# A change to a kernel

A Trainium2 kernel in raw Bass. Each change is traced through the code before it is run; then its result is given, and at the end why.

## The inputs

From the reference program:

~~~python
D_MODEL = 2048
BATCH = 1
SEQ = 256
DEPTH = 1
HEAD_DIM = 64
Q_BLOCK = 128
A_GROUPS = ((128, 1), (512, 4), (2048, 16))
A_HEADS_PER_GROUP = 4
A_HEADS = A_HEADS_PER_GROUP * len(A_GROUPS)
B_HEADS = 8
B_KV_HEADS = 2
B_WINDOW = 128
C_HEADS = 12
C_KV_HEADS = 2
CMP_BLOCK = 32
CMP_STRIDE = 16
CMP_HIDDEN = 256
SLC_BLOCK = 64
SLC_TOPK = 16
C_WINDOW = 512
N_BRANCHES = 3
D_FF = 5632
RMS_EPS = 1e-6
NEG_INF = -1e30
A_OUT = A_HEADS_PER_GROUP * HEAD_DIM
B_OUT = B_HEADS * HEAD_DIM
C_OUT = C_HEADS * HEAD_DIM
A_QKV_COLS = 3 * A_HEADS * HEAD_DIM
B_Q_COLS = B_HEADS * HEAD_DIM
B_KV_COLS = 2 * B_KV_HEADS * HEAD_DIM
C_Q_COLS = C_HEADS * HEAD_DIM
C_KV_COLS = 6 * C_KV_HEADS * HEAD_DIM
C_GATE_COLS = 3 * C_HEADS
GATE_COLS = N_BRANCHES * D_MODEL
IN_COLS = A_QKV_COLS + B_Q_COLS + B_KV_COLS + C_Q_COLS + C_KV_COLS + C_GATE_COLS + GATE_COLS
DEPTH_2 = 2
GRID_W = 64
D_MIX = D_MODEL
N_MIXERS = 4
D_GROUP = D_MIX // N_MIXERS
N_NA_HEADS = D_GROUP // HEAD_DIM
def setup_inputs(seed=0):
    out = dict(first_inputs(seed))
    for name, value in second_inputs(seed + 1).items():
        if name != "x":
            out[name + "_2"] = value
    return out
def setup_inputs(seed=0):
    import zlib
    import numpy as np
    out = dict(_drawn_inputs(seed))
    spreads = {}
    factors = {'qk_gain': 3.149,
     'sinks': 8.0,
     'cmp_pos': 8.0,
     'ffn2_norm': 2.83,
     'norm_g_2': 8.0,
     'b_ada_2': 7.006,
     'na_rel_bias_2': 8.0,
     'conv_b_2': 8.0,
     'conv_ln_g_2': 8.0,
     'conv_ln_b_2': 8.0,
     'final_g_2': 5.523}
    for name, (base, spread) in spreads.items():
        noise = np.random.default_rng([zlib.crc32(name.encode()), seed]).standard_normal(out[name].shape)
        drawn = base * np.exp(spread * noise) if base else spread * noise
        out[name] = __import__('jax').numpy.asarray(drawn.astype(out[name].dtype))
    for name, factor in factors.items():
        out[name] = (out[name] * factor).astype(out[name].dtype)
    return out
~~~

## The kernel

This version passes the check below. Parts that the changes do not touch are left out, as marked.

~~~python
from contextlib import ExitStack
from math import prod
import numpy as np
import concourse.bass as bass
from concourse import mybir
F32 = mybir.dt.float32
F32R = mybir.dt.float32r
ALU = mybir.AluOpType
ACT = mybir.ActivationFunctionType
AXX = mybir.AxisListType.X
P = 128
S = 256
TT = S // P
D = 2048
DC = D // P
FF = 5632
FC = FF // P
DH = 64
EPS = 1e-6
W2 = 2 * P
KC = 4
SLAB = KC * W2
RING = 4
SPLIT_FFN, SPLIT_MIX = 4, 3
WN, WK = 512, 2
DOWN = FC // WK
NCMP, CMP_STRIDE, CMP_END = 15, 16, 31
TAPS = 31
SHIFT = 16
SQUARE = 32
GU_GROUPS, DOWN_GROUPS = FF // WN, D // WN
GU_SLABS = 16 * GU_GROUPS
FFN_SLABS, FFN_GROUPS = GU_SLABS + DOWN * DOWN_GROUPS, GU_GROUPS + DOWN_GROUPS
PROJ, GATES, BRANCH, OUTG = 18, 24, 24, D // WN
# ... lines 35 to 37 left out
PIECE = 26
LAY_SLABS, LAY_GROUPS = 4 * PIECE + 4 + 8 * OUTG, PIECE + 4 + OUTG
S_F1, S_MIX = 0, FFN_SLABS
S_F2 = S_MIX + MIX_SLABS
S_LAY = [S_F2 + FFN_SLABS, S_F2 + FFN_SLABS + LAY_SLABS]
# ... lines 43 to 45 left out
G_LAY = [G_F2 + FFN_GROUPS, G_F2 + FFN_GROUPS + LAY_GROUPS]
G_END = G_LAY[1] + LAY_GROUPS
X_READY = [G_F1, G_MIX, G_F2, G_LAY[0], G_LAY[1], G_END]
# ... lines 49 to 55 left out
PAIR = bank_pairs()
ADA_GROUPS, ADA_LOADS = 12, 96
# ... lines 58 to 97 left out
BASE_END, MIX_END = CONST["eps"][1], CONST["cmask"][1]
# ... lines 99 to 119 left out
    half = DH // 2
# ... lines 121 to 151 left out
SCR = 2 * SLAB
AT = 2 * SLAB
SILU = AT + 2 * FC * S
# ... lines 155 to 159 left out
CRAW, CBLK, CHID = GT + 4096, GT + 4608, GT + 5568
# ... lines 161 to 168 left out
DIST = PT + sum(PW)
LQ, LV = 0, 16 * S
FX = LV + 2 * TT * 4 * P
LG = FX + 4 * S
CT = LG + 16 * S
UPAD = CT + 8 * S
UW = S + TAPS - 1
CY = UPAD + 4 * UW
NB = CY + 4 * S
LSQ = NB + 48 * DH
LT1, LT2 = LSQ + 1024, LSQ + 2048
LEB = LT2 + 1024
LPT = LEB + 2048
# ... lines 182 to 185 left out
LATE_AT = SILU
UN = max(DIST + MIX_END - BASE_END, ADA_ACC + 2 * WN)
LNX = LPT
# ... lines 189 to 191 left out
GATE_B, FINAL_B, DIAG, RES = 0, 8192, CT, CY
assert YRS + S <= LATE_AT and FINAL_B + D <= CT and DIAG + 2 * WN <= UPAD
# ... lines 194 to 199 stand in the diff
    def mark(self, *key):
        key = key[0] if len(key) == 1 else key
        self.n += 1
        self.marks[key] = self.n
        return self.handle, 1
    def after(self, *key):
        key = key[0] if len(key) == 1 else key
        return self.handle, self.marks[key] if self.final else 1
def build(nc, a, out, const, marks, final):
    ctx = ExitStack()
    with ctx:
        def sb(name, shape):
            return ctx.enter_context(nc.sbuf_tensor(name, shape, F32))
# ... lines 213 to 216 left out
        def signal(name):
            return Signal(sem(name), marks.setdefault(name, {}), final)
# ... lines 219 to 224 stand in the diff
        mod = sb("mod", [P, 2, 48])
        ascale = sb("ascale", [P, 2, DC])
        ssq = sb("ssq", [P, 2, TT, 4])
# ... lines 228 to 230 left out
        rstd = sb("rstd", [P, 6, TT])
        half_rstd = sb("half_rstd", [P, TT])
        rstd_b = sb("rstd_b", [P, S])
# ... lines 234 to 236 left out
        negmax = sb("negmax", [P, 2, 6])
        den = sb("den", [P, 2, 6])
        rden = sb("rden", [P, 2, 6])
# ... lines 240 to 246 stand in the diff
        h_plain = nc.alloc_sbuf_tensor_at("h_plain", [P, 2, DC, S], F32, offset=hx_at)
        def over(name, shape, dtype, at):
            return nc.alloc_sbuf_tensor_at(name, shape, dtype, offset=arena_at + 4 * at)
        ws = over("split_slabs", [P, SPLIT_FFN, 2, SLAB], F32R, 0)
        narrow_ws = over("narrow_split_slabs", [P, SPLIT_MIX, 2, SLAB], F32R, SHIFT)
        u_at = SHIFT + 3 * 2 * SLAB
        U = over("U", [P, UN], F32, u_at)
        ats = over("act_split", [P, 2, FC * S], F32R, u_at + AT - SHIFT)
        ada_split = over("ada_split", [P, 2, WN], F32R, u_at + ADA_ACC)
# ... lines 256 to 261 stand in the diff
        def u(start, *shape):
            v = U[0:shape[0], start:start + prod(shape[1:])]
            if len(shape) == 3:
                v = v.rearrange("p (a b) -> p a b", a=shape[1])
            if len(shape) == 4:
                v = v.rearrange("p (a b c) -> p a b c", a=shape[1], b=shape[2])
            return v
        def cst(name, rows=P):
            lo, hi = CONST[name]
            if hi <= BASE_END:
                return base[0:rows, lo:hi]
            at = DIST + lo - BASE_END if hi <= MIX_END else LATE_AT + lo - MIX_END
            return U[0:rows, at:at + hi - lo]
        def pcol(name, j=0, n=1):
            return par[:, PCOL[name] + j:PCOL[name] + j + n]
# ... lines 277 to 283 stand in the diff
        oT = u(OT, P, 4, S)
        probs_at = [u(EB, P, EW[0]), u(EB + EW[0], P, EW[1])]
        turned_at = [u(PT, P, PW[0]), u(PT + PW[0], P, PW[1])]
        lq, lv = u(LQ, P, 16, S), u(LV, P, 2 * TT, 4, P)
# ... lines 288 to 293 stand in the diff
            "ident_in", "const_in", "gain_in", "par_in", "mix_in", "late_in", "small_in", "final_in", "out_done"))
# ... lines 295 to 298 left out
        slab_done = sem("slab_done")
        evacuated = sem("evacuated")
        silu_done = sem("silu_done")
        hi_done, lo_pool, lo_vec = sem("hi_done"), sem("lo_pool"), sem("lo_vec")
# ... lines 303 to 306 left out
        block_turned = signal("block_turned")
        token_half, x_half, gained, h_rounded = (signal(n) for n in ("token_half", "x_half", "h_gained", "h_rounded"))
        h_ready, turned, squared, mean_done, root_done, rstd_ready, scaled, rounded = (signal(n) for n in (
            "h_ready", "x_turned", "squared", "mean_done", "root_done", "rstd_ready", "scaled", "rounded"))
        heads_ready, merged_ready = signal("heads_ready"), signal("merged_ready")
        pt_done = signal("params_transposed")
        pe_out = signal("small_products")
        pool_out = signal("masked_bias")
        act_out = signal("act_results")
        vec_out = signal("vector_results")
# ... lines 317 to 394 left out
        for n, parts in enumerate(slabs):
            _count[n % RING] += 16 * len(parts)
            loaded.append(_count[n % RING])
        out_slabs = {n for l in range(2) for n in range(S_LAY[l] + LAY_SLABS - 8 * OUTG, S_LAY[l] + LAY_SLABS)}
# ... lines 399 to 405 stand in the diff
        by_vector |= {S_LAY[l] + LAY_SLABS - 8 * OUTG + k for l in range(2) for k in (0, 1, 3)}
        nth, nth_pool, nth_vec, slot, before, _user, _k = {}, {}, {}, {}, {}, {}, 0
        last_branch = S_F2 - 8 * OUTG - 1
# ... lines 409 to 432 left out
        def slab_split(n):
            return (lo_vec, nth_vec[n]) if n in by_vector else (lo_pool, nth_pool[n])
        def released(n):
            return (slab_done, n + 1) if n in plain else slab_split(n)
        def slab_part(n, which, width=SLAB):
            return (ws if in_wide_ring(n) else narrow_ws)[:, slot[n], which, 0:width]
        def size(n):
            return sum(prod(dst.shape[1:]) * dst.shape[0] for dst, _ in slabs[n]) // P
        def acc(g):
            return ps[:, 2 * PAIR[g], :]
        def acc2(g):
            return ps[:, 2 * PAIR[g]:2 * PAIR[g] + 2, :]
# ... lines 445 to 451 stand in the diff
            return h_plain[:, 1, 4 * b + c, :] if by_blocks(r, b) else turn_bank(r, b, c // 2)[:, c % 2, :]
# ... lines 453 to 625 left out
        def _(pool):
            def rest(n):
                pool.wait_ge(hi_done, nth[n])
                nc.gpsimd.tensor_tensor(slab_part(n, 1, size(n)), stage[:, n % RING, 0:size(n)],
                                        slab_part(n, 0, size(n)).bitcast(F32), ALU.subtract).then_inc(lo_pool, 1)
            for n in range(S_END):
                if n == S_MIX + 8:
                    pool.wait_ge(slab_done, S_MIX)
                    pool.wait_ge(ada_red, ADA_GROUPS)
# ... lines 635 to 651 stand in the diff
                            pool.dma_start(bias_runs[p:p + 1], bias_row(l, p)).then_inc(bias_pool, 16)
                        pool.wait_ge(late_in, 16)
                        mask = cst("wmask").unsqueeze(1).unsqueeze(1).broadcast_to([P, 2, 6, DH])
                        pool.wait_ge(bias_sp, 8 * P * (l + 1))
                        pool.wait_ge(bias_pool, 8 * P * (l + 1))
                        for k in range(4):
                            nc.gpsimd.tensor_tensor(nbias[:, 2 * k:2 * k + 2], bias_windows(k), mask, ALU.add).then_inc(*pool_out.mark(l, k))
        @block.tensor
        def _(pe):
            mm = nc.tensor.matmul
            def transpose(dst, src):
                n = src.shape[0]
                return nc.tensor.transpose(dst, src, ident[0:n, 0:n])
            def split_passes(bank, n, moving, first, last, chunks=KC, width=W2, col0=0, outs=2):
# ... lines 666 to 674 left out
                for c in range(outs):
                    for kk in range(chunks):
                        at = col0 + c * P
                        ins = mm(bank[:, c * S:(c + 1) * S], w[1][:, kk, at:at + P], moving(kk, 0),
# ... lines 679 to 682 left out
            def product(g, n, outs=2, midway=None, na_head=None):
                pe.wait_ge(evacuated, g - 1)
                for k in range(4):
                    split_passes(acc(g), n + k, chunks_of(hx, k), k == 0, k == 3, outs=outs).then_inc(slab_done, 1)
                    if k == 1 and midway is not None:
# ... lines 688 to 693 stand in the diff
                    for c in range(2):
                        for kk in range(KC):
                            ins = mm(acc(g)[:, c * S:(c + 1) * S], w[:, kk, c * P:(c + 1) * P], hx[:, i, KC * k + kk, :],
                                     start=first and c == 0 and kk == 0, stop=last and c == 1 and kk == KC - 1)
# ... lines 698 to 704 stand in the diff
                def low(k):
# ... lines 706 to 728 stand in the diff
                for kk in range(WK):
                    for T in range(TT):
# ... lines 731 to 733 left out
                pe.wait_ge(*slab_split(n))
                for kk in range(WK):
                    for T in range(TT):
                        ins = mm(ps[:, 2 * pair + T, :], stationary(kk, 0)[:, T * P:(T + 1) * P], w[1][:, kk, :],
# ... lines 738 to 752 left out
            def turn_x(r, b):
                if r > 0 and b > 0:
                    pe.wait_ge(*h_ready.after(r, b - 1))
                if r == 0 and b > 1:
                    pe.wait_ge(*h_ready.after(r, b - 2))
                if r > 0:
                    pe.wait_ge(*(x_half.after(r) if b == 3 else (evacuated, X_READY[r] - 3 + b)))
                turn(r, b, x, 0)
                if r > 0 and b == 3:
                    pe.wait_ge(evacuated, X_READY[r])
                turn(r, b, x, 1).then_inc(*turned.mark(r, b))
            def turn(r, b, src, T):
                for c in range(4):
                    at = b * WN + c * P
                    last = transpose(turn_bank(r, b, c // 2)[:, c % 2, T * P:(T + 1) * P], src[:, T, at:at + P])
                return last
# ... lines 769 to 774 stand in the diff
                last.then_inc(*turned.mark(r, b))
            def ada_reduce(f, b):
                if f + b == 0:
                    pe.wait_ge(*act_out.after("ones"))
# ... lines 779 to 1033 left out
            for p in range(OUTG):
                pe.wait_ge(evacuated, g + p - 1)
                for q in range(8):
# ... lines 1037 to 1041 left out
                    else:
                        wide_passes(PAIR[g + p], n, merged_, q == 0, q == 7)
                    n += 1
# ... lines 1045 to 1052 stand in the diff
                        if p in (9, 15):
                            pe.wait_ge(*act_out.after("lv", l, p - 1))
# ... lines 1055 to 1058 left out
                        last.then_inc(*pe_out.mark("lvt", l, p))
                for p in range(PIECE):
                    if p in (10, 12, 14, 16):
                        na_scores(l, (p - 10) // 2)
                    if p in (18, 20, 22, 24):
                        if p == 18:
# ... lines 1065 to 1073 stand in the diff
                            pe.wait_ge(*act_out.after("lv", l, 9))
                        na_values(l, (p - 12) // 2)
# ... lines 1076 to 1128 left out
                for p, q0, q1 in OUT_ORDER:
                    if q0 == 0:
                        pe.wait_ge(evacuated, g + p - 1)
                    for q in range(q0, q1):
                        if p == 0 and q in (0, 4, 6):
                            pe.wait_ge(*h_ready.after("cat", l, {0: 0, 4: 1, 6: 2}[q]))
                        cat = lambda kk, i, q=q: hx[:, i, WK * q + kk, :]
                        if (p, q) == (OUTG - 1, 7):
                            last_passes(PAIR[g + p], n, cat, 4 + l)
# ... lines 1138 to 1143 stand in the diff
                                pe.wait_ge(*act_out.after("gate_b", l, p - 2))
                            mm(ps[:, 6 + p % 2, :], ones, u(DIAGS[p % 2], P, WN), start=True, stop=True
                               ).then_inc(*pe_out.mark("gate_b", l, p))
        @block.scalar
        def _(act):
            fn = nc.scalar.activation
            def chained(ins, *key):
                ins.then_inc(*act_out.mark(*key))
                act.wait_ge(*act_out.after(*key))
# ... lines 1153 to 1163 left out
            def round_upto(n):
                while cursor[0] <= min(n, len(slabs) - 1):
                    m = cursor[0]
                    if m not in plain:
                        act.wait_ge(*slab_loaded(m))
                        if before[m] is not None:
                            act.wait_ge(slab_done, before[m] + 1)
                        rounded_part(m).then_inc(hi_done, 1)
                    cursor[0] += 1
            square_n = [0]
            def squares(r, b):
                if b == 3:
                    nc.scalar.preload_act_table_set("sqrt_and_others")
                for T in range(TT):
                    if r > 0 and b == 3 and T == 0:
                        act.wait_ge(*x_half.after(r))
                    elif r > 0:
# ... lines 1181 to 1187 stand in the diff
                act.wait_ge(*mean_done.after(r))
                fn(root[:, r % 2, :], meansq[:, r % 2, :], ACT.Sqrt, bias=eps, scale=1.0 / D).then_inc(*root_done.mark(r))
            def round_h(r, b, gain):
                act.wait_ge(*(block_turned if by_blocks(r, b) else turned).after(r, b))
                for c in range(4):
                    m = 4 * b + c
# ... lines 1194 to 1199 stand in the diff
                    act.wait_ge(*h_ready.after(r, b - 2))
                for c in range(4):
# ... lines 1202 to 1206 left out
            def silu(f, j, s0, r):
                act.wait_ge(slab_done, s0 + 16 * j + 8)
# ... lines 1209 to 1225 left out
            def ffn_act(f, s0, g0, r):
# ... lines 1227 to 1248 left out
                for i in range(DOWN * DOWN_GROUPS):
                    round_upto(s0 + GU_SLABS + i)
                    if i == 10:
# ... lines 1252 to 1259 stand in the diff
                    round_upto(S_F1 + b)
                round_h(0, b, pcol("ffn1_norm", 0, DC))
                round_upto(S_F1 + b)
# ... lines 1263 to 1361 left out
            for p in range(8):
                round_upto(n + 2 * p + 4)
                act.wait_ge(*vec_out.after("merged", 2, p))
                fn(msp[:, 0, 2 * p:2 * p + 2, :], merged[:, 2 * p:2 * p + 2, :], ACT.Identity, scale=0.5).then_inc(*rounded.mark("merged", p))
            n += 16
            for p in range(1, OUTG + 1):
                round_upto(n + min(8 * p + 6, 8 * OUTG + 3))
                round_h(2, p - 1, pcol("ffn2_norm", 0, DC))
                if p < OUTG:
                    squares(2, p - 1)
# ... lines 1372 to 1385 stand in the diff
                    if q in (2, 3) or q >= 18:
                        act.wait_ge(slab_done, s0 + 4 * q + 4)
                        if q - 1 == 2 or q - 1 >= 18:
                            act.wait_ge(evacuated, g0 + q)
                        fn(u(LT2, P, 512), acc(g0 + q), ACT.Tanh, scale=0.5).then_inc(*act_out.mark("lexp", l, q))
# ... lines 1391 to 1452 left out
                for i in range(8 * OUTG):
                    round_upto(n + min(i + 4, 8 * OUTG - 1))
                    for p in range(OUTG):
                        if i == GATE_AT[p]:
                            act.wait_ge(*pe_out.after("gate_b", l, p))
# ... lines 1458 to 1463 stand in the diff
            act.wait_ge(*rstd_ready.after(5))
# ... lines 1465 to 1470 left out
            act.dma_start(out[0, P:2 * P, D // 2:D], u(RES, P, TT, D)[:, 1, D // 2:D]).then_inc(out_done, 16)
        @block.vector
        def _(dve):
            v = nc.vector
            def chained(ins, *key):
                ins.then_inc(*vec_out.mark(*key))
                dve.wait_ge(*vec_out.after(*key))
# ... lines 1478 to 1480 left out
            def rstd_of(r):
                first, step, half = newton[:, 0, :], newton[:, 1, :], newton[:, 2, :]
                dve.wait_ge(*mean_done.after(r))
                chained(v.tensor_scalar(half, meansq[:, r % 2, :], -0.5 / D, -0.5 * EPS, ALU.mult, ALU.add), "half", r)
# ... lines 1485 to 1488 left out
                v.scalar_tensor_tensor(rstd[:, r, :], step, 1.5, first, ALU.add, ALU.mult).then_inc(*rstd_ready.mark(r))
            def rest_h(r, b, gain):
                for half in range(2):
                    dve.wait_ge(*rounded.after(r, b, half))
                    m = 4 * b + 2 * half
                    for c in range(2):
# ... lines 1495 to 1512 stand in the diff
                    v.tensor_copy(hx[:, 0, m:m + 2, :], shifted(b)[:, 2 * half:2 * half + 2, :]).then_inc(*h_rounded.mark(r, b, half))
                dve.wait_ge(*h_rounded.after(r, b, 1))
                v.tensor_tensor(hx[:, 1, 4 * b:4 * b + 4, :], shifted(b), hx[:, 0, 4 * b:4 * b + 4, :].bitcast(F32), ALU.subtract
                                ).then_inc(*h_ready.mark(r, b))
            def scale_x(r, b):
                for T in range(TT):
                    cols = slice(b * WN, (b + 1) * WN)
                    v.tensor_scalar(y[:, T, cols], x[:, T, cols], rstd[:, r, T:T + 1], None, ALU.mult).then_inc(*scaled.mark(r, b, T))
            def norm_mix():
# ... lines 1522 to 1526 left out
                last.then_inc(*vec_out.mark("rdiag"))
                v.tensor_scalar(half_rstd[:, :], rstd[:, 1, :], 0.5, None, ALU.mult).then_inc(*vec_out.mark("half_rstd"))
                rest_h(1, 3, pcol("mix_norm", 0, DC))
                dve.wait_ge(*pe_out.after("rstd_b"))
                chained(v.tensor_copy(rstd_b[:, :], ps[:, 5, 0:S]), "rstd_b")
            def by_token(n):
                return rstd_b[:, :].unsqueeze(1).broadcast_to([P, n, S])
            def norm_layer(l):
                r, s0 = 3 + l, S_LAY[l]
# ... lines 1536 to 1550 stand in the diff
                    v.tensor_tensor(slab_part(n, 1), stage[:, n % RING, :], slab_part(n, 0).bitcast(F32), ALU.subtract).then_inc(lo_vec, 1)
            def ada(f, m):
# ... lines 1553 to 1557 left out
                if k == 0:
                    ins = v.tensor_scalar(total, w[:, 0, :], cact[:, 0:1], None, ALU.mult)
                else:
                    dve.wait_ge(ada_load, ADA_LOADS * f + m)
                    ins = v.scalar_tensor_tensor(total, w[:, 0, :], cact[:, 2 * k:2 * k + 1], total, ALU.mult, ALU.add)
# ... lines 1563 to 1584 left out
            def ffn_vec(f, s0, g0, r):
# ... lines 1586 to 1649 left out
                for i in range(DOWN * DOWN_GROUPS):
# ... lines 1651 to 1654 left out
                        turn_act(GU_GROUPS - 1, i - 4)
                    if i == 11:
# ... lines 1657 to 1666 stand in the diff
                dve.wait_ge(ada_picked, ADA_GROUPS * (f + 1))
                chained(v.tensor_tensor(mod[:, f, :], mod[:, f, :], pcol("b_ada_2", 48 * f, 48), ALU.add), "mod", f)
                chained(v.scalar_tensor_tensor(ascale[:, f, :], mod[:, f, 16:32], 1.0, pcol("norm_g_2", 16 * f, 16), ALU.add, ALU.mult),
# ... lines 1670 to 1887 left out
            for l in range(2):
                s0, g0 = S_LAY[l], G_LAY[l]
                norm_layer(l)
# ... lines 1891 to 1896 stand in the diff
                        col = pcol("conv_w_2a" if l == 0 else "conv_w_2b", at)
                        src = upad[:, c, k:k + S]
                        if k == 0:
                            ins = v.tensor_scalar(cy[:, c, :], src, col, pcol("conv_b_2", 4 * l + c), ALU.mult, ALU.add)
                        else:
                            dve.wait_ge(*vec_out.after("tap", l, c, k - 1))
                            ins = v.scalar_tensor_tensor(cy[:, c, :], src, col, cy[:, c, :], ALU.mult, ALU.add)
                        ins.then_inc(*vec_out.mark("tap", l, c, k))
                def by_place(t):
                    return t.rearrange("p c s -> p s c")
                def some_taps(p, part):
                    if p >= TAP0:
                        if p == TAP0 and part == 0:
                            dve.wait_ge(evacuated, g0 + 4)
                        at = (p - TAP0) * TAPN + part * TAPN // 4
                        taps(at, at + TAPN // 4)
                def evacuate(q):
# ... lines 1914 to 1925 stand in the diff
                    elif q in (4, 5):
                        ins = v.tensor_scalar(lq[:, c2:c2 + 2, :], k2, DH ** -0.5, None, ALU.mult)
                    elif q in (6, 7):
                        ins = v.tensor_copy(lq[:, 4 + c2:6 + c2, :], k2)
                    elif q in (8, 9, 14, 15):
                        ins = v.tensor_copy(u(LT1 + 512 * (q % 2), P, 512), bank)
                    elif q in (10, 11):
                        ins = v.tensor_scalar(lq[:, 8 + c2:10 + c2, :], k2, DH ** -0.5, None, ALU.mult)
                    elif q in (12, 13):
                        ins = v.tensor_copy(lq[:, 12 + c2:14 + c2, :], k2)
                    elif q in (16, 17):
                        ins = v.tensor_copy(fx[:, c2:c2 + 2, :], k2)
                    else:
                        dve.wait_ge(*act_out.after("lexp", l, q))
                        ins = v.scalar_tensor_tensor(lgate[:, 2 * (q - 18):2 * (q - 18) + 2, :], u(LT2, P, 2, S), 1.0, k2, ALU.add, ALU.mult)
# ... lines 1941 to 1972 left out
                def rotate(q):
# ... lines 1974 to 1981 left out
                    v.tensor_tensor(pair, pair, t, ALU.add).then_inc(*vec_out.mark("rotq", l, q))
                def diagonal(p):
                    for c in range(4):
                        col = mod[:, l, 32 + 4 * p + c:33 + 4 * p + c]
                        if c == 0 and p > 1:
# ... lines 1987 to 1994 stand in the diff
                            for k in range(4):
                                dve.wait_ge(*pool_out.after(l, k))
# ... lines 1997 to 2003 stand in the diff
                        mu = u(LT2 + 512, P, S)
                        chained(v.tensor_scalar(mu, ps[:, 1, 0:S], 1.0 / 512, None, ALU.mult), "mu", l)
                        mub = u(LT2 + 512, P, 1, S).broadcast_to([P, 4, S])
                        v.tensor_tensor(cy, cy, mub, ALU.subtract).then_inc(*vec_out.mark("centred", l))
                    if p in (18, 20, 22, 24):
# ... lines 2009 to 2015 stand in the diff
                    some_taps(p, 1)
# ... lines 2017 to 2021 left out
                    if 19 <= p < 23:
                        c = p - 19
                        dve.wait_ge(*pe_out.after("fp", l, c))
# ... lines 2025 to 2124 left out
                for i in range(8 * OUTG):
# ... lines 2126 to 2129 left out
                    for p in range(OUTG - 1):
                        if i == OUT_DONE[p] + 1:
# ... lines 2132 to 2137 stand in the diff
            dve.wait_ge(*vec_out.after("final", 3))
            for k in range(2):
# ... lines 2140 to 2163 left out
~~~

## The check

Each version is built for the chip and then run in the instruction-level simulator with its race detector on. The run must end, and the outputs must be finite and agree with the reference within bounds. A version can fail by a data race, a semaphore race, a deadlock, NaN or inf, wrong values, a read of memory that it has not written, or a refusal by the build. The simulator fills memory that was never written with NaN and refuses most reads of bytes that still belong to an earlier tile.

## Change 1, to the kernel above

~~~diff
--- before.py
+++ after.py
@@ -194,6 +194,14 @@
 assert RES + TT * D <= LSQ
 DIAGS = (LT2 + 512, DIAG)
 assert LATE_AT + CONST_COLS - MIX_END <= UN
+RAW_GROUPS = 2
+XW = S + 2
+RAW = LV - 64
+RAW_BY_POOL = (0, 1, 6, 8, 10)
+RAW_END = RAW_GROUPS * DC // KC
+MASKED = RAW_END + 4
+TURN_AT, ROUND_AT = 13, (21, 29, 30)
+assert RAW + 2 * DC * XW <= UPAD and RAW + (2 * DC - 4) * XW <= DIAG
 class Signal:
     def __init__(self, handle, marks, final):
         self.handle, self.marks, self.final, self.n = handle, marks, final, 0
@@ -219,6 +227,7 @@
         x = sb("x_res", [P, TT, D])
         hx_at = nc.sbuf_base
         hx = sbr("h_split", [P, 2, DC, S])
+        kcs = sb("kcs", [P, 3, NCMP])
         stage = sb("stage", [P, RING, SLAB])
         base = sb("base_consts", [P, BASE_END])
         par = sb("params", [P, PARAMS])
@@ -240,7 +249,6 @@
         gn = sb("gn", [P, TT, 36])
         kc = sb("kc", [P, NCMP])
         vc = sb("vc", [P, 2, DH])
-        kcs = sb("kcs", [P, 3, NCMP])
         arena_pad = (-(-hx_at // 32) * 32 - -(-nc.sbuf_base // 32) * 32) % 256 // 4
         arena = sb("arena", [P, arena_pad + SHIFT + 3 * 2 * SLAB + UN])
         arena_at = nc.sbuf_base - (SHIFT + 3 * 2 * SLAB + UN) * 4
@@ -256,6 +264,11 @@
         ones_r = sbr("ones_split", [P, P])
         blocks_r = sbr("blocks_split", [P, P])
         squares_split = over("squares_split", [P, 2, 2, 2 * S], F32R, u_at + SQ_SPLIT)
+        raw_views = [(nc.alloc_sbuf_tensor_at("raw_split_0", [P, DC * S + DC * XW], F32R, offset=hx_at),
+                      nc.alloc_sbuf_tensor_at("raw_plain_0", [P, DC * S + DC * XW], F32, offset=hx_at), DC * S),
+                     (over("raw_split_1", [P, 2 * DC * XW], F32R, u_at + RAW), over("raw_plain_1", [P, 2 * DC * XW], F32, u_at + RAW), DC * XW)]
+        raw_last = over("raw_split_last", [P, XW], F32R, u_at + SILU)
+        shift_out = sb("shift_out", [P, 2])
         osp = over("heads_split", [P, 12, 2, S], F32R, u_at + OSP)
         msp = over("merged_split", [P, 2, DC, S], F32R, u_at + MSP)
         ps = ctx.enter_context(nc.psum_tensor("ps", [P, 8, 512], F32))
@@ -277,7 +290,7 @@
         ident, ones, blocks, eps = cst("ident"), cst("ones"), cst("blocks"), cst("eps")
         lnx = u(LNX, P, S)
         lgt, w2 = u(LGT, P, 3, 32), u(W2C, P, 2, 2, DH)
-        y = u(SCR, P, TT, D)
+        y = u(CY, P, TT, D)
         yrs = u(YRS, P, S)
         merged = u(GT, P, 48, S)
         qk, vn = u(QK, P, 25, S), u(VN, P, TT, 9, P)
@@ -288,6 +301,20 @@
         lgate, cT, cy = u(LG, P, 16, S), u(CT, P, 8, S), u(CY, P, 4, S)
         upad, fx = u(UPAD, P, 4, UW), u(FX, P, 4, S)
         nbias = u(NB, P, 8, 6, DH)
+        def raw_part(l, i, m):
+            if (l, i, m) == (0, 0, DC - 1):
+                return raw_last[:, :]
+            at = m * XW + (raw_views[l][2] if i else 0)
+            return raw_views[l][0][:, at:at + XW]
+        def raw_block(l, b):
+            at = raw_views[l][2] + 4 * b * XW
+            return raw_views[l][1][:, at:at + 4 * XW].rearrange("p (c w) -> p c w", c=4)[:, :, 0:S]
+        def by_tensor(l, b):
+            return b == 3 or (l, b) == (1, 2)
+        def raw_source(l, b, c):
+            if by_tensor(l, b):
+                return raw_bank(l, b, c // 2)[:, c % 2, :]
+            return raw_block(l, b)[:, c, :]
         def shifted(b):
             return u(LSQ + 1024 * (b % 2), P, 4, S)
         ident_in, const_in, gain_in, par_in, mix_in, late_in, small_in, final_in, out_done = (sem(n) for n in (
@@ -399,7 +426,7 @@
         in_wide_ring = lambda n: n < S_MIX or S_F2 <= n < S_LAY[0] or n in out_slabs
         stage_starts = (S_F1, S_F2 - 8 * OUTG, S_F2, S_LAY[0] + LAY_SLABS - 8 * OUTG, S_END - 8 * OUTG)
         by_vector = {n for n in wide if n % 2 and n - max(s for s in stage_starts if s <= n) >= 4}
-        by_vector |= {n for l in range(2) for n in range(S_LAY[l] + 2, S_LAY[l] + 4 * PIECE)}
+        by_vector |= {n for l in range(2) for n in range(S_LAY[l], S_LAY[l] + 4 * PIECE) if n - S_LAY[l] not in RAW_BY_POOL}
         by_vector |= {S_F2 + 1, S_F2 + 3}
         by_vector -= {s + 16 * j + 5 for s in (S_F1, S_F2) for j in range(1, GU_GROUPS + 1)}
         by_vector |= {proj_at(p) + 2 for p in range(1, PROJ)} | {S_GATES + 4 * p + 2 for p in range(GATES)}
@@ -445,7 +472,11 @@
         def gate_acc(f):
             return 1 - PAIR[(G_F1, G_F2)[f]]
         def turn_bank(r, b, half):
-            return ps[:, (6 if r in (1, 2) or b % 2 == 0 else 4) + half, :].rearrange("p (c s) -> p c s", c=2)
+            return ps[:, (6 if r in (1, 2) or b % 2 == (r > 2) else 4) + half, :].rearrange("p (c s) -> p c s", c=2)
+        def raw_bank(l, b, half):
+            return ps[:, (6 if b == 3 else 4) + half, :].rearrange("p (c s) -> p c s", c=2)
+        def raw_out(l, q, c):
+            return ps[:, 2 * PAIR[G_LAY[l] + q] + c, 0:XW]
         def by_blocks(r, b):
             return r in (1, 2) and b < 3
         def turned_x(r, b, c):
@@ -635,17 +666,16 @@
                     pool.dma_start(U[:, DIST:DIST + MIX_END - BASE_END], const[:, BASE_END:MIX_END]).then_inc(mix_in, 16)
                     for kv in range(2):
                         pool.dma_start(w2[:, kv], a["cmp_w2"][0, kv].rearrange("(c p) n -> p c n", p=P)).then_inc(mix_in, 16)
-                if n == S_LAY[0] + 3:
+                if n == S_LAY[0] + MASKED:
                     pool.wait_ge(slab_done, S_LAY[0])
                     pool.wait_ge(ada_red, 2 * ADA_GROUPS)
                     pool.dma_start(U[:, LATE_AT:LATE_AT + CONST_COLS - MIX_END], const[:, MIX_END:CONST_COLS]
                                    ).then_inc(late_in, 16)
-                if n == S_LAY[1] + 1:
-                    pool.wait_ge(*scaled.after(4, 1, 1))
                 if n not in plain and n not in by_vector:
                     rest(n)
                 for l in range(2):
-                    if n == S_LAY[l] + 4:
+                    if n == S_LAY[l] + MASKED:
+                        pool.wait_ge(*turned.after(3 + l, 3))
                         if l == 1:
                             pool.wait_ge(*h_ready.after("cat", 0, 2))
                         for p in range(P // 2, P):
@@ -688,6 +718,40 @@
                         product_midway(midway)
                     if k == 1 and na_head is not None:
                         na_transposes(*na_head)
+            def raw_product(l, q):
+                r, g, n = 3 + l, G_LAY[l] + q, S_LAY[l] + 4 * q
+                pe.wait_ge(evacuated, g - 1)
+                for k in range(4):
+                    if q == 0:
+                        pe.wait_ge(*h_ready.after("raw", l, k))
+                    w = [slab_part(n + k, i).rearrange("p (c w) -> p c w", c=KC) for i in range(2)]
+                    pe.wait_ge(hi_done, nth[n + k])
+                    for c in range(2):
+                        for kk in range(KC):
+                            for i in range(2):
+                                mm(raw_out(l, q, c), w[0][:, kk, c * P:(c + 1) * P], raw_part(l, i, KC * k + kk),
+                                   start=k + kk + i == 0, stop=False)
+                    pe.wait_ge(*slab_split(n + k))
+                    for c in range(2):
+                        for kk in range(KC):
+                            last = mm(raw_out(l, q, c), w[1][:, kk, c * P:(c + 1) * P], raw_part(l, 0, KC * k + kk),
+                                      start=False, stop=k == 3 and kk == KC - 1)
+                    last.then_inc(slab_done, 1)
+                    if q == 0 and k == 0:
+                        pe.wait_ge(*x_half.after(r))
+                        turn_raw(l, 3, 0)
+                        pe.wait_ge(evacuated, X_READY[r])
+                        turn_raw(l, 3, 1).then_inc(*turned.mark("raw", l, 3))
+                    if q == 1:
+                        turn_scaled(r, k)
+                if q == 0:
+                    pe.wait_ge(*vec_out.after("rdiag", l))
+                    mm(ps[:, 5, 0:S], ones, u(LNX, P, S), start=True, stop=True).then_inc(*pe_out.mark("scales", l))
+            def turn_raw(l, b, T):
+                for c in range(4):
+                    at = b * WN + c * P
+                    last = transpose(raw_bank(l, b, c // 2)[:, c % 2, T * P:(T + 1) * P], x[:, T, at:at + P])
+                return last
             def first_product(g, n, r):
                 def passes(k, which, i, first=False, last=False):
                     w = slab_part(n + k, which).rearrange("p (c w) -> p c w", c=KC)
@@ -698,7 +762,7 @@
                     return ins
                 def high(k):
                     pe.wait_ge(hi_done, nth[n + k])
-                    pe.wait_ge(*(rounded if r == 1 else h_rounded).after(r, k, 1))
+                    pe.wait_ge(*rounded.after(r, k, 1))
                     passes(k, 0, 0, first=k == 0)
                     pe.wait_ge(*slab_split(n + k))
                     passes(k, 1, 0)
@@ -706,23 +770,11 @@
                     pe.wait_ge(*h_ready.after(r, k))
                     passes(k, 0, 1, last=k == 3).then_inc(slab_done, 1)
                 pe.wait_ge(evacuated, g - 1)
-                if r == 1:
-                    for k in range(4):
-                        high(k)
-                        low(k)
-                        if k == 1:
-                            turn_x(1, 3)
-                else:
-                    high(0)
-                    turn_scaled(r, 2)
-                    high(1)
-                    low(0)
-                    turn_scaled(r, 3)
-                    high(2)
-                    low(1)
-                    high(3)
-                    low(2)
-                    low(3)
+                for k in range(4):
+                    high(k)
+                    low(k)
+                    if k == 1:
+                        turn_x(1, 3)
             def wide_passes(pair, n, stationary, first, last):
                 w = [slab_part(n, i).rearrange("p (c w) -> p c w", c=WK) for i in range(2)]
                 pe.wait_ge(hi_done, nth[n])
@@ -769,6 +821,8 @@
             def turn_scaled(r, b):
                 if b > 1:
                     pe.wait_ge(*gained.after(r, b - 2, 1))
+                else:
+                    pe.wait_ge(*vec_out.after("rstd_b", r - 3))
                 for T in range(TT):
                     pe.wait_ge(*scaled.after(r, b, T))
                     last = turn(r, b, y, T)
@@ -1045,8 +1099,6 @@
             ffn(1, S_F2, G_F2, 2)
             for l in range(2):
                 s0, g0 = S_LAY[l], G_LAY[l]
-                turn_scaled(3 + l, 0)
-                turn_scaled(3 + l, 1)
                 def lay_lag(p):
                     if p in (8, 9, 14, 15):
                         pe.wait_ge(evacuated, g0 + p + 1)
@@ -1065,9 +1117,11 @@
                             pe.wait_ge(*vec_out.after("rotq", l, 13))
                             pe.wait_ge(*act_out.after("lv", l, 15))
                         ret_scores(l, (p - 18) // 2)
-                    if p == 0:
-                        first_product(g0, s0, 3 + l)
+                    if p < RAW_GROUPS:
+                        raw_product(l, p)
                     else:
+                        if p == RAW_GROUPS:
+                            pe.wait_ge(*h_ready.after(3 + l, 3))
                         product(g0 + p, s0 + 4 * p, na_head=(l, p - 11) if 10 < p <= 18 else None)
                     if p in (12, 14, 16, 18):
                         if p == 12:
@@ -1138,6 +1192,10 @@
                         else:
                             wide_passes(PAIR[g + p], n, cat, q == 0, q == 7)
                         n += 1
+                        if l == 0 and (p, q) == (OUTG - 1, 3):
+                            pe.wait_ge(evacuated, X_READY[4] - 1)
+                            turn_raw(1, 2, 0)
+                            turn_raw(1, 2, 1).then_inc(*turned.mark("raw", 1, 2))
                         if q == 3:
                             pe.wait_ge(*vec_out.after("diag", l, p))
                             if p > 1:
@@ -1181,7 +1239,8 @@
                         act.wait_ge(evacuated, X_READY[r] - 3 + b)
                     if square_n[0]:
                         act.wait_ge(*squared.after(square_n[0] - 1))
-                    fn(ps[:, 7 if r in (1, 3) and b < 3 else 5, :], x[:, T, b * WN:(b + 1) * WN], ACT.Square, accum_out=ssq[:, r % 2, T, b:b + 1]
+                    dump = u(LSQ, P, WN) if r == 4 and b < 3 else ps[:, 7 if r == 4 or r in (1, 3) and b < 3 else 5, :]
+                    fn(dump, x[:, T, b * WN:(b + 1) * WN], ACT.Square, accum_out=ssq[:, r % 2, T, b:b + 1]
                        ).then_inc(*squared.mark(square_n[0]))
                     square_n[0] += 1
             def rstd_of(r):
@@ -1194,6 +1253,13 @@
                     last = fn(hx[:, 0, m, :], turned_x(r, b, c), ACT.Identity, scale=gain[:, m:m + 1])
                     if c % 2:
                         last.then_inc(*rounded.mark(r, b, c // 2))
+            def round_raw(l, b):
+                act.wait_ge(*(turned.after("raw", l, b) if by_tensor(l, b) else block_turned.after(3 + l, b)))
+                for c in range(4):
+                    m = 4 * b + c
+                    last = fn(raw_part(l, 0, m)[:, 0:S], raw_source(l, b, c), ACT.Identity, scale=ascale[:, l, m:m + 1])
+                    if c % 2:
+                        last.then_inc(*rounded.mark("raw", l, b, c // 2))
             def gain_h(r, b, gain, shift):
                 act.wait_ge(*turned.after(r, b))
                 if b > 1:
@@ -1252,8 +1318,11 @@
                         round_act(f, GU_GROUPS - 1)
                     if i >= DOWN and i % DOWN == 6:
                         squares(r + 1, i // DOWN - 1)
-                    if f == 0 and i >= DOWN and i % DOWN == 10:
-                        round_h(1, i // DOWN - 1, pcol("mix_norm", 0, DC))
+                    if i >= DOWN and i % DOWN == 10:
+                        if f == 0:
+                            round_h(1, i // DOWN - 1, pcol("mix_norm", 0, DC))
+                        else:
+                            round_raw(0, i // DOWN - 1)
             act.wait_ge(*vec_out.after("par", 0))
             for b in range(4):
                 if b > 1:
@@ -1372,14 +1441,14 @@
             ffn_act(1, S_F2, G_F2, 2)
             for l in range(2):
                 s0, g0 = S_LAY[l], G_LAY[l]
-                round_upto(s0 + 1 - l)
+                round_upto(s0 + 1)
                 squares(3 + l, 3)
                 rstd_of(3 + l)
                 round_upto(s0 + 2)
+                round_raw(l, 3)
                 for b in range(4):
+                    round_upto(s0 + 7 + b)
                     gain_h(3 + l, b, ascale[:, l, :], mod[:, l, 0:16])
-                    if b == 2:
-                        round_upto(s0 + 3)
                 for p in range(PIECE + 1):
                     round_upto(s0 + min(4 * p + 2, 4 * PIECE))
                     q = p - 1
@@ -1458,6 +1527,8 @@
                             fn(u(GATE_B, P, D)[:, p * WN:(p + 1) * WN], ps[:, 6 + p % 2, :], ACT.Copy).then_inc(*act_out.mark("gate_b", l, p))
                         if p < 3 and i == OUT_DONE[p] + 2:
                             squares(4 + l, p)
+                        if l == 0 and p < 3 and i == ROUND_AT[p]:
+                            round_raw(1, p)
                 round_upto(s0 + LAY_SLABS - 1)
             squares(5, 3)
             rstd_of(5)
@@ -1495,18 +1566,40 @@
                         last = v.scalar_tensor_tensor(hx[:, 1, m + c, :], turned_x(r, b, 2 * half + c), gain[:, m + c:m + c + 1],
                                                       hx[:, 0, m + c, :].bitcast(F32), ALU.mult, ALU.subtract)
                 last.then_inc(*h_ready.mark(r, b))
-            def turn_block(r, b, a):
+            def turn_block(r, b, a, ks=range(P // SQUARE)):
                 tokens, cols = slice(a * SQUARE, (a + 1) * SQUARE), slice(b * WN, (b + 1) * WN)
                 src = x[tokens, :, cols].rearrange("p t (c w) -> p t c w", c=4)
-                dst = h_plain[:, 1, 4 * b:4 * b + 4, :].rearrange("p c (t s) -> p t c s", t=TT)
-                if a == 0:
+                dst = (raw_block(r - 3, b) if r >= 3 else h_plain[:, 1, 4 * b:4 * b + 4, :]).rearrange("p c (t s) -> p t c s", t=TT)
+                if a == 0 and 0 in ks:
                     dve.wait_ge(evacuated, X_READY[r] - 3 + b)
-                for k in range(P // SQUARE):
+                for k in ks:
                     part = slice(k * SQUARE, (k + 1) * SQUARE)
                     last = v.transpose(dst[part, :, :, tokens], src[:, :, :, part])
-                if a == P // SQUARE - 1:
+                if a == P // SQUARE - 1 and P // SQUARE - 1 in ks:
                     last.then_inc(*block_turned.mark(r, b))
+            def shift_columns(l):
+                for m0, m1 in ((0, DC - 1), (DC - 1, DC)) if l == 0 else ((0, DC),):
+                    n = m1 - m0
+                    if (l, m0) == (0, DC - 1):
+                        hi = raw_last[:, :].rearrange("p (c w) -> p c w", c=1)[:, :, S:XW]
+                    else:
+                        hi = raw_views[l][0][:, m0 * XW:m1 * XW].rearrange("p (c w) -> p c w", c=n)[:, :, S:XW]
+                    at = raw_views[l][2]
+                    lo = raw_views[l][0][:, at + m0 * XW:at + m1 * XW].rearrange("p (c w) -> p c w", c=n)[:, :, S:XW]
+                    src = mod[:, l, m0:m1].unsqueeze(2).broadcast_to([P, n, XW - S])
+                    chained(v.tensor_copy(hi, src), "shift_hi", l, m0)
+                    last = v.tensor_tensor(lo, src, hi.bitcast(F32), ALU.subtract)
+                last.then_inc(*vec_out.mark("shift_columns", l))
+            def rest_raw(l, b):
+                for half in range(2):
+                    dve.wait_ge(*rounded.after("raw", l, b, half))
+                    for c in (2 * half, 2 * half + 1):
+                        m = 4 * b + c
+                        last = v.scalar_tensor_tensor(raw_part(l, 1, m)[:, 0:S], raw_source(l, b, c), ascale[:, l, m:m + 1],
+                                                      raw_part(l, 0, m)[:, 0:S].bitcast(F32), ALU.mult, ALU.subtract)
+                last.then_inc(*h_ready.mark("raw", l, b))
             def split_h(r, b):
+                dve.wait_ge(slab_done, S_LAY[r - 3] + 4 * RAW_GROUPS - 4 + b + 1)
                 for half in range(2):
                     m = 4 * b + 2 * half
                     dve.wait_ge(*gained.after(r, b, half))
@@ -1536,15 +1629,17 @@
                 mean(r)
                 rstd_of(r)
                 dve.wait_ge(*rstd_ready.after(r))
-                for b in range(3):
+                slab_lo(s0 + 2)
+                rest_raw(l, 3)
+                slab_lo(s0 + 3)
+                for T in range(TT):
+                    last = v.tensor_scalar(u(LNX, P, TT, P)[:, T, :], ident, rstd[:, r, T:T + 1], None, ALU.mult)
+                last.then_inc(*vec_out.mark("rdiag", l))
+                scale_x(r, 0)
+                slab_lo(s0 + 4)
+                for b in range(1, 4):
                     scale_x(r, b)
-                split_h(r, 0)
-                scale_x(r, 3)
-                slab_lo(s0 + 2)
-                split_h(r, 1)
-                split_h(r, 2)
-                slab_lo(s0 + 3)
-                split_h(r, 3)
+                slab_lo(s0 + 5)
             def slab_lo(n):
                 if n in by_vector:
                     dve.wait_ge(hi_done, nth[n])
@@ -1657,10 +1752,15 @@
                         rest_act(GU_GROUPS - 1)
                     if i >= DOWN and i % DOWN == 3:
                         residual(i // DOWN - 1)
-                    if f == 0 and i >= DOWN and 4 <= i % DOWN < 8:
-                        turn_block(1, i // DOWN - 1, i % DOWN - 4)
-                    if f == 0 and i >= DOWN and i % DOWN == 11:
-                        rest_h(1, i // DOWN - 1, pcol("mix_norm", 0, DC))
+                    if f == 1 and i == DOWN + 3:
+                        shift_columns(0)
+                    if i >= DOWN and 4 <= i % DOWN < 8:
+                        turn_block(r + 1, i // DOWN - 1, i % DOWN - 4)
+                    if i >= DOWN and i % DOWN == 11:
+                        if f == 0:
+                            rest_h(1, i // DOWN - 1, pcol("mix_norm", 0, DC))
+                        else:
+                            rest_raw(0, i // DOWN - 1)
                 modulation(f)
                 residual(DOWN_GROUPS - 1)
             def modulation(f):
@@ -1891,6 +1991,30 @@
                 for edge in (slice(0, TAPS // 2), slice(TAPS // 2 + S, UW)):
                     last = v.memset(upad[:, :, edge], 0.0)
                 last.then_inc(*vec_out.mark("pad", l))
+                def raw_evacuate(q):
+                    dve.wait_ge(slab_done, s0 + 4 * q + 4)
+                    if q == 0:
+                        dve.wait_ge(*pe_out.after("scales", l))
+                        chained(v.tensor_copy(rstd_b[:, :], ps[:, 5, 0:S]), "rstd_b", l)
+                        dve.wait_ge(*vec_out.after("pad", l))
+                    parts = [upad[:, 2 * q + c, TAPS // 2:TAPS // 2 + S] for c in range(2)]
+                    for c in range(2):
+                        v.tensor_scalar(shift_out[:, c:c + 1], raw_out(l, q, c)[:, S:S + 1], 0.5, None, ALU.mult)
+                        ins = v.tensor_tensor(parts[c], raw_out(l, q, c)[:, 0:S], rstd_b[:, :], ALU.mult)
+                    ins.then_inc(evacuated, 1)
+                    dve.wait_ge(evacuated, g0 + q + 1)
+                    for c in range(2):
+                        ins = v.tensor_scalar(parts[c], parts[c], 0.5, shift_out[:, c:c + 1], ALU.mult, ALU.add)
+                    ins.then_inc(*vec_out.mark("raw_values", l, q))
+                raw_evacuate(0)
+                slab_lo(s0 + 7)
+                split_h(3 + l, 0)
+                split_h(3 + l, 1)
+                slab_lo(s0 + 9)
+                split_h(3 + l, 2)
+                split_h(3 + l, 3)
+                raw_evacuate(1)
+                slab_lo(s0 + 11)
                 def taps(first_tap, last_tap):
                     for at in range(first_tap, min(last_tap, 4 * TAPS)):
                         k, c = at // 4, at % 4
@@ -1914,12 +2038,9 @@
                     bank, k2 = acc(g0 + q), acc(g0 + q).rearrange("p (c s) -> p c s", c=2)
                     c2 = 2 * (q % 2)
                     dve.wait_ge(slab_done, s0 + 4 * q + 4)
-                    if q in (0, 1):
-                        if q == 0:
-                            dve.wait_ge(*vec_out.after("pad", l))
-                        ins = v.tensor_scalar(upad[:, c2:c2 + 2, TAPS // 2:TAPS // 2 + S], k2, 0.5, None, ALU.mult)
-                    elif q in (2, 3):
+                    if q in (2, 3):
                         dve.wait_ge(*act_out.after("lexp", l, q))
+                        dve.wait_ge(*vec_out.after("raw_values", l, q - 2))
                         mid = upad[:, c2:c2 + 2, TAPS // 2:TAPS // 2 + S]
                         dve.wait_ge(evacuated, g0 + q - 1)
                         ins = v.scalar_tensor_tensor(mid, u(LT2, P, 2, S), 1.0, mid, ALU.add, ALU.mult)
@@ -1987,8 +2108,8 @@
                             dve.wait_ge(*pe_out.after("gate_b", l, p - 2))
                         last = v.tensor_scalar(u(DIAGS[p % 2], P, 4, P)[:, c, :], ident, col, None, ALU.mult)
                     last.then_inc(*vec_out.mark("diag", l, p))
-                for p in range(PIECE + 1):
-                    if p > 0:
+                for p in range(RAW_GROUPS, PIECE + 1):
+                    if p > RAW_GROUPS:
                         evacuate(p - 1)
                     if 10 <= p < 18:
                         if p == 10:
@@ -1997,7 +2118,7 @@
                         na_biased(p - 10)
                     if p in (13, 15, 17, 19):
                         heads_out("na", (p - 13) // 2)
-                    if 0 < p < PIECE:
+                    if RAW_GROUPS < p < PIECE:
                         slab_lo(s0 + 4 * p + 2)
                     if p == 22:
                         dve.wait_ge(*pe_out.after("mean", l))
@@ -2009,7 +2130,7 @@
                         decay(p - 18)
                         decay(p - 17)
                     some_taps(p, 0)
-                    if 0 < p < PIECE:
+                    if RAW_GROUPS < p < PIECE:
                         slab_lo(s0 + 4 * p + 3)
                     if 13 <= p < 17:
                         rotate(p - 3)
@@ -2132,6 +2253,13 @@
                             residual(p)
                             if p + 2 < OUTG:
                                 diagonal(p + 2)
+                            if (l, p) == (0, 0):
+                                shift_columns(1)
+                    if l == 0 and TURN_AT <= i < TURN_AT + 16:
+                        b, a, half = (i - TURN_AT) // 8, (i - TURN_AT) % 8 // 2, i % 2 != TURN_AT % 2
+                        turn_block(4, b, a, (2, 3) if half else (0, 1))
+                    if l == 0 and i - 1 in ROUND_AT:
+                        rest_raw(1, ROUND_AT.index(i - 1))
                 residual(OUTG - 1)
             rstd_of(5)
             dve.wait_ge(*rstd_ready.after(5))
~~~

### Trace

1. Hunks in order.
- Constants: RAW_GROUPS=2, XW=258, RAW=LV-64, RAW_BY_POOL, MASKED=12, TURN_AT, ROUND_AT, one assert with two conditions.
- `kcs` moves to sit behind `h_split`; `raw_views`, `raw_last`, `shift_out` are added; `y` moves from SCR to CY.
- Helpers `raw_part`, `raw_block`, `by_tensor`, `raw_source`; the `by_vector` set changes.
- PSUM: `turn_bank` parity flips for r>2; `raw_bank` (banks 4,5 or 6,7) and `raw_out` (the pair of group q) are new.
- Pool: late constants and bias DMAs move to slab MASKED; the `scaled.after(4, 1, 1)` wait goes.
- PE: `raw_product`, `turn_raw`; `first_product` serves only r==1; `turn_scaled` waits for "rstd_b"; `turn_raw(1, 2, ...)` runs inside layer 0's output stage.
- ACT: Square's dump operand changes, `round_raw` is added, the layer prologue is reordered.
- DVE: `turn_block` in halves, `shift_columns`, `rest_raw`, `split_h` wait, `raw_evacuate`, new slab_lo order.

2. Layer 0's raw buffer: does it fit over `h_split`? DC*S + DC*XW = 4096 + 4128 = 8224 words, against 8192 in `hx`. The 32 extra words (128 bytes) land in `kcs`, which has 3*15 = 45 words and now follows `hx`. High parts lie at m*258; m=14 ends at 3870, and m=15 would end at 4128, past 4096. The line `if (l, i, m) == (0, 0, DC - 1): return raw_last[:, :]` removes that overlap.

3. `raw_last` lies at SILU, which is LATE_AT. Could the late-constant DMA land while PE still reads it? Slab 10 is in RAW_BY_POOL, so Pool runs rest(10) first and waits for hi_done of slab 10. ACT makes that only after `act.wait_ge(slab_done, before[m] + 1)`. With three narrow slots used in turn, before[10] is slab 7, the last slab of the raw groups. The slot assignment is in left-out lines; on that reading the DMA follows every `raw_last` read.

4. Accumulation in `raw_out`: c=0 and c=1 use banks 2*PAIR and 2*PAIR+1, 258 words each, below 512. Each has one start at k=kk=i=0 and its stop at k=3, kk=3 of the low pass. Separate banks mean that one start cannot clear the other's bits.

5. `y` at CY: 14456 to 18552, exactly LSQ, overlapping `cy` and `nbias`. The bias DMAs write `nbias`; `pool.wait_ge(*turned.after(3 + l, 3))` puts them behind the last read of `y`. Taps start behind `evacuated, g0 + 4`, which is later than group 1, whose slabs carry `turn_scaled`. That closes the overlap.

6. Layer 1's raw buffer: RAW = 4032, ending at 12288. The low part of m=12 starts at 4032+4128+3096 = 11256, and DIAG is 11264 to 11776. Block 3 is filled only in layer 1, but `shift_columns(1)` writes columns 256 and 257 of all sixteen chunks at `(l, p) == (0, 0)`. For m=12 that is 11512 and 11513; for m=13 it is 11770 and 11771. Both pairs are inside DIAG. After `residual(1)` comes `diagonal(3)`, and `DIAGS[3 % 2]` is DIAG, so all 512 words are rewritten. The low shift values of m=12 and m=13 are therefore replaced by diagonal entries: zero except at partition 120 for m=12 and 122 for m=13 in column 256, where a gate value stands. On a chip this is a finite corruption of layer 1's shift sum by two channels. Its size against the bounds cannot be told from the page.

7. PSUM during the raw transposes, layer 0 first. `raw_bank(0, 3, half)` gives banks 6 and 7. ACT's `squares(3, 3)` has r=3, b=3, so the dump is bank 5. "scales" also writes bank 5, but waits for "rdiag", which DVE makes after `rstd_ready`, hence after the squares. Layer 0 is clean here.

8. Layer 1, same places. The dump reads `u(LSQ, P, WN) if r == 4 and b < 3 else ps[:, 7 if r == 4 or r in (1, 3) and b < 3 else 5, :]`. With r=4, b=3 the first test is false and the index is 7. ACT's Square writes the whole of bank 7, 512 columns on 128 partitions, once for T=0 and once for T=1. Meanwhile `raw_bank(1, 3, half)` is 6 + half, so chunks c=2 and c=3 of block 3 are transposed into bank 7, at columns (c%2)*256 + T*128.

9. Is anything ordering the two? PE, in `raw_product(1, 0)` after k=0:
`pe.wait_ge(*x_half.after(r))`, `turn_raw(l, 3, 0)`, `pe.wait_ge(evacuated, X_READY[r])`, `turn_raw(l, 3, 1)`.
ACT, at the layer's start: `round_upto(s0 + 1)`, then `squares(3 + l, 3)`, with `act.wait_ge(*x_half.after(r))` for T=0 and `evacuated` for T=1.
Both engines are released by the same `x_half` increment from DVE. PE's earlier waits in `raw_product` are `evacuated` at g - 1, h_ready("raw",1,0), hi_done and the split of slab s0; ACT rounds s0 and s0+1 before the squares, so hi_done says nothing about them. PE waits on no `squared`, `mean_done` or `rdiag` mark before these transposes; "rdiag" comes after all four k. On ACT's side the only additional wait is for its own previous square, and it waits for `turned("raw",1,3)` only in `round_raw(1, 3)`, after the squares. Nothing orders the pair.

10. Consequence: two engines write the same bytes of bank 7 unordered. If a Square lands after a transpose, `round_raw` and `rest_raw` read squares in place of x for m=14 and 15. The Trainium skill's page on PSUM says that two engines on one bank and quadrant at once raise a collision, and asks for semaphore guards by bank. Here even the addresses coincide.

11. Remaining places. `turn_raw(1, 2, ...)` uses banks 4,5, and r=4 squares with b<3 go to SBUF at LSQ, so those do not meet. Gate product p=3 also uses bank 7; ACT's copy of it precedes the squares on ACT. Whether PE's block-3 transposes also follow that copy is helped by x_half from `residual(3)`, whose body is left out. `shift_out` [P,1] scalars are written before `ins` and read after the `evacuated, g0 + q + 1` wait, so they are ordered.

12. Weighing. Step 6 is an overwrite, first read at k=3 of `raw_product(1, 0)`. Step 9 is an unordered write pair on every schedule, between ACT's `squares(4, 3)` and PE's `turn_raw(1, 3, ...)`, met at the start of layer 1 and so earlier. No deadlock or refusal by the build appeared in the printed lines. The forecast is a data race on PSUM bank 7.

Verdict before the run: it fails with a data race (chance of passing: 6 in 100).

### Result

The version failed with a data race.

~~~text
PsumBankConflict: PSUM bank conflict (core 0): PE WRITE(ps) and the earlier Activation WRITE(ps) both use PSUM bank 7, partitions 0-31, and nothing orders them: the earlier instruction is Activation instruction #1464 and engine PE is only synchronized with Activation instructions through #1462.
Prior Instruction I-28694 : ACT Activation wait:S[squared]>=38 out=[dt.float32@ps_set+3584:[[4096, 128], [1, 512]], dt.float32@ssq_set+3:[[16, 128], [1, 1]]] in=[dt.float32@x_res_set+1536:[[4096, 128], [1, 512]], 0, 1, 0] func=ActivationFunctionType.Square  update:S[squared]++1
Current Instruction I-21490 :  PE Matmult out=[dt.float32@ps_set+3584:[[4096, 128], [1, 128]]] in=[dt.float32@base_consts_set:[[385, 128], [1, 128]], dt.float32@x_res_set+1792:[[4096, 128], [1, 128]]] start_tensor_calc=True stop_tensor_calc=True is_transpose=True tile_size=(128, 128) tile_position=(0, 0) 
~~~

## Trying a fix

Step 9 found it: Activation #1464, the Square at `squared>=38`, and PE's transpose of `x_res+1792` share bank 7; PE is synchronized only through #1462. Keep every r=4 dump in LSQ. Step 6's overwrite is mended too: diagonal 3 moves past RAW's end, 12288.

~~~diff
--- before.py
+++ after.py
@@ -193,5 +193,5 @@
 assert YRS + S <= LATE_AT and FINAL_B + D <= CT and DIAG + 2 * WN <= UPAD
 assert RES + TT * D <= LSQ
-DIAGS = (LT2 + 512, DIAG)
+DIAGS = (LT2 + 512, DIAG, LT2 + 512, DIAG + 2 * WN)
 assert LATE_AT + CONST_COLS - MIX_END <= UN
 RAW_GROUPS = 2
@@ -202,5 +202,5 @@
 MASKED = RAW_END + 4
 TURN_AT, ROUND_AT = 13, (21, 29, 30)
-assert RAW + 2 * DC * XW <= UPAD and RAW + (2 * DC - 4) * XW <= DIAG
+assert RAW + 2 * DC * XW <= DIAGS[3] and DIAGS[3] + WN <= UPAD and RAW + (2 * DC - 4) * XW <= DIAG
 class Signal:
     def __init__(self, handle, marks, final):
@@ -1201,5 +1201,5 @@
                             if p > 1:
                                 pe.wait_ge(*act_out.after("gate_b", l, p - 2))
-                            mm(ps[:, 6 + p % 2, :], ones, u(DIAGS[p % 2], P, WN), start=True, stop=True
+                            mm(ps[:, 6 + p % 2, :], ones, u(DIAGS[p], P, WN), start=True, stop=True
                                ).then_inc(*pe_out.mark("gate_b", l, p))
         @block.scalar
@@ -1240,5 +1240,5 @@
                     if square_n[0]:
                         act.wait_ge(*squared.after(square_n[0] - 1))
-                    dump = u(LSQ, P, WN) if r == 4 and b < 3 else ps[:, 7 if r == 4 or r in (1, 3) and b < 3 else 5, :]
+                    dump = u(LSQ, P, WN) if r == 4 else ps[:, 7 if r in (1, 3) and b < 3 else 5, :]
                     fn(dump, x[:, T, b * WN:(b + 1) * WN], ACT.Square, accum_out=ssq[:, r % 2, T, b:b + 1]
                        ).then_inc(*squared.mark(square_n[0]))
@@ -2107,5 +2107,5 @@
                         if c == 0 and p > 1:
                             dve.wait_ge(*pe_out.after("gate_b", l, p - 2))
-                        last = v.tensor_scalar(u(DIAGS[p % 2], P, 4, P)[:, c, :], ident, col, None, ALU.mult)
+                        last = v.tensor_scalar(u(DIAGS[p], P, 4, P)[:, c, :], ident, col, None, ALU.mult)
                     last.then_inc(*vec_out.mark("diag", l, p))
                 for p in range(RAW_GROUPS, PIECE + 1):
~~~

All r=4 squares leave PSUM, so the transposes own bank 7. `gain_h` first reuses LSQ after `mean_done`. Diagonal 3 occupies 12288 to 12800, clear of the raw columns and of UPAD at 13312; `cT` is likely dead there, since group 0 has already consumed all of `cat`. The main risk is an unseen user of either region, or a later layer 1 race that this stop hid. A pass is more likely than not. Chance of passing: 74 in 100.

The patched version passed the check.

The race detector reported no race, and the values stay within bounds; the patched version was not run on a chip. The dump move cures the fault and keeps the whole change. Moving diagonal 3 was not run alone, so its effect is not proven. That LSQ and the words from 12288 are free rests partly on left-out lines, as does the finish of group 0 before `diagonal(3)`.

## Why change 1 failed

The deciding rule is on the Trainium skill's PSUM page: two engines must not touch one bank and quadrant at once. Before the change the dump for layer 1's block 3 was bank 5, and the transposes of scaled x followed `scaled`, hence the squares. The change transposes raw x, which needs no `rstd`, and so lost that order; it also moved the dump to bank 7, where two of the four chunks are transposed. A chip risks a collision error or squares in place of x.

The trace in hindsight. Step 5 is wrong in one point: the printed DMAs write `bias_runs`, and Pool's `ALU.add` writes `nbias`. The same wait on `turned` stands before both, so the order holds for Pool; the DMAs that `bias_sp` counts are in left-out lines.

Step 6's "two channels" counts only the gate values: the other 254 channels of chunks 12 and 13 would lose their low shift parts to zeros. The overlap with DIAG is confirmed by arithmetic only. The patched version removes it together with the race, so the runs do not tell what it would have done by itself. Step 6 did not test whether those early writes also meet PE's read of `diagonal(1)`; no run reported such a race.

Steps 8 and 9 decided it. Step 3 rested on left-out slot lines, and step 11 partly on the unseen body of `residual`. The passing run speaks for both in the simulator, since the patch touches neither place.

To carry over. When a change moves a PSUM scratch write or the transposes of a block to an earlier point, list every engine that uses each bank and quadrant then, and find a wait, or a chain of waits, that orders each pair of engines. An increment that releases both engines does not by itself order them.
